# A change to a kernel

A Trainium2 kernel in raw Bass. Each change is traced through the code before it is run; then its result is given, and at the end why.

## The inputs

From the reference program:

~~~python
D_MODEL = 1024
BATCH = 1
SEQ = 256
DEPTH = 2
GRID_W = 64
CTX_LEN = 256
N_EVEN = (DEPTH + 1) // 2
N_ODD = DEPTH // 2
C_HYENA = D_MODEL // 2
C_NA = D_MODEL - C_HYENA
NA_HEAD_DIM = 32
NA_HEADS = C_NA // NA_HEAD_DIM
NA_WIN_R = 8
NA_WIN_C = 16
NA_QB = 16
NA_BAND = NA_QB + NA_WIN_C
HYENA_ORDER = 2
HYENA_SHORT = 3
HYENA_EMB = 33
HYENA_BANDS = (HYENA_EMB - 1) // 2
HYENA_FILTER_HID = 64
HYENA_FAST_DECAY = 0.3
HYENA_SLOW_DECAY = 1.5
HYENA_TARGET = 1e-2
F_GROUPS = 4
D_FF = 2816
N_EXPERTS = 8
TOP_K = 2
D_FF_EXPERT = 3584
N_MOD = 6
EPS = 1e-6
NEG_INF = -1e30
N_MIXERS = 2
N_RET = (DEPTH + 1) // 2
N_S5 = DEPTH // 2
RET_HEADS = 4
RET_DK = D_MODEL // RET_HEADS
RET_DV = 2 * RET_DK
RET_QK = RET_HEADS * RET_DK
RET_V = RET_HEADS * RET_DV
RET_PROJ = 2 * RET_QK + 2 * RET_V
RET_CHUNK = 128
ROPE_BASE = 10000.0
S5_GROUP = 16
S5_GROUPS = D_MODEL // S5_GROUP
S5_STATE = 64
DT_MIN = 1e-3
DT_MAX = 1e-1
CONV_W = 3
_drawn_inputs = setup_inputs
def setup_inputs(seed=0):
    out = dict(first_inputs(seed))
    for name, value in second_inputs(seed + 1).items():
        if name != "x":
            out[name + "_2"] = value
    return out
def setup_inputs(seed=0):
    import zlib
    import numpy as np
    out = dict(_drawn_inputs(seed))
    spreads = {}
    factors = {'hy_f_b1': 2.96,
     'hy_f_b2': 3.605,
     'na_rpb': 4.767,
     's5_lam_re_2': 64.0,
     's5_log_dt_2': 120.672,
     's5_b_re_2': 192.016,
     's5_b_im_2': 23.382,
     's5_c_re_2': 172.856,
     's5_c_im_2': 25.269,
     'ffn_conv_b_2': 5.171,
     'final_norm_g_2': 22.693,
     'hy_f_freq': 3.258,
     's5_lam_im_2': 5.511,
     'hy_short_b': 2.702,
     'b_router': 2.708}
    for name, (base, spread) in spreads.items():
        noise = np.random.default_rng([zlib.crc32(name.encode()), seed]).standard_normal(out[name].shape)
        drawn = base * np.exp(spread * noise) if base else spread * noise
        out[name] = __import__('jax').numpy.asarray(drawn.astype(out[name].dtype))
    for name, factor in factors.items():
        out[name] = (out[name] * factor).astype(out[name].dtype)
    return out
~~~

## The kernel

This version passes the check below. Parts that the changes do not touch are left out, as marked.

~~~python
import math
from contextlib import ExitStack
import numpy as np
import concourse.bass as bass
from concourse import mybir
F32 = mybir.dt.float32
F32R = mybir.dt.float32r
I32 = mybir.dt.int32
U32 = mybir.dt.uint32
ACT = mybir.ActivationFunctionType
ALU = mybir.AluOpType
AX = mybir.AxisListType
P = 128
D = 1024
KD = D // P
SEQ = 256
TT = SEQ // P
EPS = 1e-6
NEG = -1e30
BANK = 512
# ... lines 21 to 26 left out
GRID_W = 64
GRID_R = SEQ // GRID_W
WIN_R, WIN_C = 8, 16
RPB_R, RPB_C = 2 * WIN_R - 1, 2 * WIN_C - 1
# ... lines 31 to 36 left out
RET_HEADS = 4
RET_DK = 256
# ... lines 39 to 53 left out
    def step(self, ins, sem=None):
        sem = sem or self.own
        self.n[sem.name] = self.n.get(sem.name, 0) + 1
        ins.then_inc(sem, 1)
        return sem, self.n[sem.name]
    def link(self, ins, sem=None):
        self.eng.wait_ge(*self.step(ins, sem))
# ... lines 61 to 63 left out
    def link(self, ins):
        self.n += 1
        ins.then_inc(self.own, 1)
        self.eng.wait_ge(self.own, self.rnd * self.per + self.n)
class Stream:
    def __init__(self, items, landed, done, earlier, done_earlier):
        self.items, self.landed, self.done = items, landed, done
        self.earlier, self.done_earlier = earlier, done_earlier
        self.first = {}
        for i, it in enumerate(items):
# ... lines 74 to 76 left out
    def wait_done(self, eng, i):
        eng.wait_ge(self.done, self.done_earlier + i + 1)
ADA_GROUPS = N_MOD * D // TILE
def ada_tiles(a, w, g):
    return [(f"ada{a}_{g}", w[P * k:P * (k + 1), TILE * g:TILE * (g + 1)], 1) for k in range(KD)]
def col_tile(name, w, j):
    return (name, w[:, 256 * j:256 * (j + 1)], 8)
def half_tiles(name, w, col):
    return [(name, w[BANK * h:BANK * (h + 1), col:col + BANK], 4) for h in range(2)]
# ... lines 86 to 91 stand in the diff
    order = []
    for c in range(MOE_STEPS):
        for name, chunk in (("w1", c), ("w2", c - 2), ("w3", c)):
            if 0 <= chunk < MOE_CHUNKS:
# ... lines 96 to 124 left out
    first = [t for t in order if t[1] != "w2" and t[2] == 0]
    return sorted(first, key=lambda t: t[0], reverse=True) + order[len(first):]
def build(nc, A, out):
    with ExitStack() as ctx:
# ... lines 129 to 131 left out
        def sem(name):
            if name not in sems:
                sems[name] = ctx.enter_context(nc.semaphore(name))
            return sems[name]
# ... lines 136 to 156 left out
        ri, wu, wd = A["ret_w_in_2"][0], A["ffn_w_up_2"], A["ffn_w_down_2"]
        def conv_ffn_tiles(layer):
            tiles = []
            for j in range(FF // 256):
# ... lines 161 to 167 stand in the diff
        items += ada_tiles(3, wb[1], 0)
        items += conv_ffn_tiles(0)
        items += [col_tile("s5_in", A["s5_w_in_2"][0], j) for j in range(4)]
        items += ada_tiles(3, wb[1], 1) + ada_tiles(3, wb[1], 2)
        items += row_tiles("glu", A["s5_w_glu_2"][0])
        items += conv_ffn_tiles(1)
        sbm = Stream(items, [sem(f"landed_b{i}") for i in range(RING)], sem("tiles_done"), [0] * RING, moe_first)
        ring = sb("ring", [P, RING, TILE])
        ring_at = nc.sbuf_base - 4 * RING * TILE
        X = sb("X", [P, TT, D])
        h_at = nc.sbuf_base
        H = sb("H", [P, TT, D])
        HT = sb("HT", [P, KD, SEQ])
        ht_at = nc.sbuf_base - 4 * KD * SEQ
        ad_at = nc.sbuf_base
        AD = sb("AD", [P, N_MOD * D])
        G = sb("G", [P, D])
# ... lines 185 to 193 left out
        arena_at = nc.sbuf_base
        arena = sb("arena", [P, ARENA])
        PS = [ctx.enter_context(nc.psum_tensor(f"bank{i}", [P, BANK], F32)) for i in range(8)]
        def at(off, *shape, parts=P):
            n = int(np.prod(shape))
            assert off + n <= ARENA
            v = arena[0:parts, off:off + n]
            names = "abcd"[:len(shape)]
            if len(shape) > 1:
                v = v.rearrange(f"p ({' '.join(names)}) -> p {' '.join(names)}",
                                **{k: s for k, s in zip(names[1:], shape[1:])})
            return v
# ... lines 206 to 209 left out
        def bank(i, a=None):
            return PS[i][:, :] if a is None else PS[i][:, :].rearrange("p (a b) -> p a b", a=a)
# ... lines 212 to 226 left out
        bn6 = small[:, 104:116].rearrange("p (t s) -> p t s", t=2)
        bn2 = small[:, 116:120].rearrange("p (t s) -> p t s", t=2)
# ... lines 229 to 236 left out
        QT = at(3072, 4, SEQ)
# ... lines 238 to 301 left out
        RET_TILES = 2 * RET_HEADS
        HID_FFN, HID_CF = 0, [FF // 256, 2 * (FF // 256)]
        GAIN_USES = {"ffn": 2, "four": 3, "moe": 4, "fin0": 5, "fin1": 9}
        def parts(name, at_byte, off, *shape):
            return nc.alloc_sbuf_tensor_at(name, [P, *shape], F32R, offset=at_byte + 4 * off)
# ... lines 307 to 318 left out
        MHTH = [parts(f"hidden_high{i}", arena_at, 8192 + 512 * i, 4, P) for i in range(2)]
        MHTL = [parts(f"hidden_low{i}", arena_at, 9216 + 512 * i, 4, P) for i in range(2)]
# ... lines 321 to 325 left out
        XGH = parts("tokens_high", ad_at, 0, KD, P)
        XGL = parts("tokens_low", ad_at, D, KD, P)
# ... lines 328 to 338 left out
        CUR = at(17280, 4, TT)
# ... lines 340 to 389 left out
        HT_HIGH = {"ret_qk": parts("ret_ht_high", arena_at, 16640, KD, SEQ)}
        for name in ("ffn_up", "cf_up0", "cf_up1"):
            HT_HIGH[name] = parts(f"ht_high_{name}", arena_at, 8192, KD, SEQ)
        HT_LOW = parts("ht_low", h_at, 0, KD, SEQ)
        HID_HIGH = parts("hid_high", arena_at, 0, FF_CHUNKS, SEQ)
        HID_LOW = [parts("hid_low0", arena_at, 10240, 16, SEQ), parts("hid_low1", ht_at, 0, FF_CHUNKS - 16, SEQ)]
        def high_of(part, n):
            if part == "ret_qk" and n >= RET_IN_HALVES:
                return RET_OUT_HIGH[n % 4][:, :]
            ring_of = RET_HIGH if part == "ret_qk" else UP_HIGH
            return ring_of[n % 4 if part == "cf_up0" and n >= UP_HALVES else n % len(ring_of)][:, :]
        def low_of(i, q):
            return RING_LOW[:, i % RING, HALF * q:HALF * q + HALF]
# ... lines 403 to 406 left out
        def ret_halves(first, last):
            return [(2 * (i - 2) + h, i, h) for i in range(first, last) for h in range(2)]
        def ret_out_halves(j):
            return [(RET_IN_HALVES + 2 * j + h, sbm.first["ret_out"] - sbm.first["ret_qk"] + j, h) for h in range(2)]
# ... lines 411 to 423 left out
        assert [t[1:] for t in pair_list if t[0] == "H"] == moe_tiles
# ... lines 425 to 512 left out
        def moe_tensor(pe, mod_rows):
# ... lines 514 to 550 left out
            pe.wait_ge(sem("modr_ready"), 8)
# ... lines 552 to 745 left out
            def wide(j, p, r, g):
                def main(kind, c, q):
                    half = half_of(kind, c, q)
                    w_high, w_low = WH[half % SPLIT], WL[half % SPLIT]
                    pe.wait_ge(sem("w_lo"), j * HALVES + (half + 1))
                    for m in range(2):
                        if kind == "w2":
                            high, low, k, b = MHTH[c % 2], MHTL[c % 2], q, 4 + m
                            first, last = c == 0 and q == 0, c == MOE_CHUNKS - 1 and q == 3
                        else:
                            high, low, k, b = XGH, XGL, 2 * q + m, 0 if kind == "w1" else 1
# ... lines 757 to 763 left out
                    quarter_part(kind, c, h, pair_at["H", kind, c, h], XGX, MHTX, XW1, XW3, XSUM).then_inc(sem("tile_used"), 1)
# ... lines 765 to 832 left out
        def moe_scalar(act, ch):
# ... lines 834 to 881 left out
                    tile_wait(act, g, mid_at["H", "w1", s, block_tiles(s) - 1])
# ... lines 883 to 888 left out
                        tile_wait(act, g, mid_at["H", "w2", s - 2, block_tiles(s - 2) - 1])
# ... lines 890 to 901 left out
            def wide(j, p, r, g):
                def split(kind, c, first=0, last=4):
                    for q in range(first, last):
                        half = half_of(kind, c, q)
# ... lines 906 to 919 left out
                def hidden_high(c):
# ... lines 921 to 923 left out
                    act.activation(MHTL4[c % 2], YW3, ACT.Copy).then_inc(sem("hid_turned"), 1)
# ... lines 925 to 944 left out
        def moe_vector(dve, ch, mod_ready):
# ... lines 946 to 1035 left out
            def pick(lk, light, heavy):
# ... lines 1037 to 1039 left out
                for t in range(TT):
                    where, gate = CUR[:, 0, t:t + 1], CUR[:, 1, t:t + 1]
# ... lines 1042 to 1044 left out
                    where, gate = CUR[:, 2, t:t + 1], CUR[:, 3, t:t + 1]
# ... lines 1046 to 1056 left out
            def tokens_low(r):
                dve.wait_ge(sem("xg_high"), r + 1)
                dve.tensor_tensor(out=XGL[:, 0:4, :], in0=bank(0, 4), in1=XGH[:, 0:4, :], op=ALU.subtract)
                dve.tensor_tensor(out=XGL[:, 4:8, :], in0=bank(1, 4), in1=XGH[:, 4:8, :], op=ALU.subtract).then_inc(sem("heavy_x"), 1)
# ... lines 1061 to 1128 left out
            def wide(j, p, r, g):
                def split(kind, c, first=0, last=4):
                    for q in range(first, last):
                        half = half_of(kind, c, q)
                        i = moe_first + pair_at["H", kind, c, q // 2]
                        dve.wait_ge(sem("w_high"), j * HALVES + (half + 1))
                        dve.tensor_tensor(out=WL[half % SPLIT][:, :], in0=slot(i)[:, HALF * (q % 2):HALF * (q % 2) + HALF],
                                          in1=WH[half % SPLIT][:, :], op=ALU.subtract).then_inc(sem("w_lo"), 1)
# ... lines 1137 to 1152 left out
                for c in range(1, MOE_STEPS):
# ... lines 1154 to 1161 left out
                    elif c < MOE_CHUNKS:
# ... lines 1163 to 1171 left out
                for n in range(2):
                    c = slice(BANK * n, BANK * n + BANK)
                    dve.tensor_tensor(out=YE[:, c], in0=bank(4 + n), in1=ada_part(5)[:, c], op=ALU.mult)
                tile_wait(dve, g, pair_at["H", "w2", MOE_CHUNKS - 1, 1])
# ... lines 1176 to 1183 left out
        RT = at(0, RET_HEADS, 384)
        RCOS, RSIN = at(1536, SEQ), at(1792, SEQ)
        RM = [at(2048 + 512 * i, 2, SEQ) for i in range(2)]
        QR = at(3072, 2 * RET_HEADS, SEQ)
# ... lines 1188 to 1200 stand in the diff
        RXT = at(15360, BANK)
        UT = at(0, KD, SEQ)
        SBR, SBI = at(2048, KD, 2, P), at(9728, KD, 2, P)
        CFR, CFI, NCFR = at(4096, S5_TILES, 32), at(11776, S5_TILES, 32), at(12800, S5_TILES, 32)
# ... lines 1205 to 1209 left out
        def in_modr(off, *shape):
            names = "abc"[:len(shape)]
            v = MODR[:, :, :].rearrange("p g n -> p (g n)")[:, off:off + int(np.prod(shape))]
# ... lines 1213 to 1217 left out
        SU = spare[:, D + BANK:D + BANK + P]
# ... lines 1219 to 1223 left out
        def s5_step(i):
            t, pair = divmod(i, S5_PAIRS)
# ... lines 1226 to 1229 left out
        GLS = [at(off, BANK) for off in (5120, 18432)]
        GLT = at(17920, BANK)
        def b2_pool(pool, ch, gain, mod_bias):
            pool.wait_ge(sem("x_ready"), 4)
            pool.dma_start(RT, A["t_ret"]).then_inc(sem("ret_landed"), 16)
# ... lines 1235 to 1241 left out
            for k in range(6):
# ... lines 1243 to 1250 left out
                pool.tensor_tensor(out=c1, in0=c1, in1=a, op=ALU.subtract)
# ... lines 1252 to 1269 left out
                pool.tensor_tensor(out=SQ[b][1], in0=SW[i % 4], in1=sin, op=ALU.mult).then_inc(sem("s5_s"), 1)
            gain("fin1", A["final_norm_g_2"])
        def ret_turn_evac(act, ch, h):
            for t in range(TT):
# ... lines 1274 to 1285 stand in the diff
            if step == 0:
                dve.wait_ge(sem("s5_dt"), 1)
                tt(th, lam_im, dt, ALU.mult)
# ... lines 1289 to 1292 left out
            elif step == 1:
                to_period(EA[:, 2], EA[:, 0], EA[:, 1], 0, sem("s5_arg"))
            elif step == 2:
                to_period(EA[:, 3], EA[:, 0], EA[:, 1], 1, sem("s5_arg"))
        def s5_vector(dve, ch, tt, ts, stt, to_period, take_columns, normalise, turn_evac_cols, mod_ready, mod_here):
# ... lines 1298 to 1316 left out
            tt(fi, t0, t1, ALU.subtract)
            tt(fi, fi, den, ALU.mult)
            dve.wait_ge(sem("s5_table"), 6)
            for h in range(2):
                tiles = slice(16 * h, 16 * h + 16)
# ... lines 1322 to 1334 left out
            stt(CFI, CTMP[0], -1.0, CFI, ALU.mult, ALU.subtract, sem("s5_c"))
            tt(CFR, CFR, CTMP[1], ALU.subtract, sem("s5_c"))
            ts(NCFR, CFR, -1.0, None, ALU.mult, s=sem("s5_c"))
            def skip_term(g):
# ... lines 1339 to 1344 left out
                stt(SU, UT[:, q, P * t:P * t + P], s5_d[:, q:q + 1], PS[2 + g % 2][:, 0:P], ALU.mult, ALU.add, sem("s5_du"))
# ... lines 1346 to 1354 left out
            for i in range(S5_STEPS):
                t, q, half, j = s5_step(i)
# ... lines 1357 to 1427 left out
        def _(pool):
# ... lines 1429 to 1447 left out
            def bias_load(gi):
                t, h0 = gi // 4, 4 * (gi % 4)
                for rr in range(2):
                    for h in range(4):
                        off = ((h0 + h) * RPB_R + WIN_R - 1 - (2 * t + rr)) * RPB_C + WIN_C - GRID_W
# ... lines 1453 to 1482 left out
        def _(pe):
# ... lines 1484 to 1504 left out
            def mod_rows(st, a, g, first, last, b):
                for k in range(first, last):
                    i = st.first[f"ada{a}_{g}"] + k
                    st.need(pe, i)
                    for j in range(4):
                        mm = pe.matmul(PS[b][32 * j:32 * j + 32, :], CB[:, k, :], slot(i)[:, BANK * j:BANK * (j + 1)],
                                       start=k == 0, stop=k == KD - 1)
                    mm.then_inc(st.done, 1)
            def mod_spread(a, g, which, b=0):
                pe.wait_ge(sem("modr_ready"), 3 * a + g + 1)
# ... lines 1515 to 1517 left out
            def mod_taken(which):
                act_n, dve_n = mod_evacs(which)
                pe.wait_ge(sem("mod_act"), act_n)
                pe.wait_ge(sem("mod_dve"), dve_n)
# ... lines 1522 to 1528 left out
            def split_ready(part, n):
                pe.wait_ge(sem("up_low"), SPLIT_BASE[part] + n + 1)
            def split_columns(part, i, n, b):
                pe.wait_ge(sem("ht_low"), 2 * SPLIT_PARTS.index(part) + 2)
                split_ready(part, n + 1)
                for m in range(2):
                    o, c = PS[b][:, SEQ * m:SEQ * m + SEQ], slice(P * m, P * m + P)
                    for k in range(KD):
                        high = high_of(part, n + k // 4).rearrange("p (k n) -> p k n", k=4)[:, k % 4, c]
                        low = low_of(i, k // 4).rearrange("p (k n) -> p k n", k=4)[:, k % 4, c]
# ... lines 1539 to 1544 left out
            def three_products(o, x_high, x_low, w_high, w_low, start, stop):
                pe.matmul(o, x_low, w_high, start=start, stop=False)
                pe.matmul(o, x_high, w_high, start=False, stop=False)
                return pe.matmul(o, x_high, w_low, start=False, stop=stop)
            def split_rows_out(st, part, hid_base):
                base = st.first[SPLIT_DOWN[part]]
                for j in range(FF // 256):
# ... lines 1552 to 1554 left out
                    for t in range(TT):
                        tok = slice(P * t, P * t + P)
# ... lines 1557 to 1563 left out
                    mm.then_inc(st.done, 1)
            def rows_out(st, name, lhs, tiles, wait=None):
                base = st.first[name]
                for j in range(tiles):
# ... lines 1568 to 1579 left out
                    mm.then_inc(st.done, 1)
            def gated_ffn(st, up, down, hid_base, third=None):
                base = st.first[up]
                for j in range(FF // 256):
# ... lines 1584 to 1587 left out
                    for s in range(2):
                        i = base + 2 * j + s
                        if j == 0:
                            st.need(pe, i)
                            columns(st, i, s, HT).then_inc(st.done, 1)
                        else:
                            split_columns(up, i, 4 * (j - 1) + 2 * s, 2 * (j % 2) + s).then_inc(st.done, 1)
# ... lines 1595 to 1635 left out
            for j in range(6):
# ... lines 1637 to 1642 left out
                columns(sa, base + j, j % 4, HT).then_inc(sa.done, 1)
# ... lines 1644 to 1651 left out
            for j in range(2):
                sa.need(pe, base + j)
                columns(sa, base + j, 4 + j, HT).then_inc(sa.done, 1)
            base = sa.first["k_in"]
            for j in range(2):
# ... lines 1657 to 1662 left out
                columns(sa, base + j, 7 if j == 0 else 1, HCT).then_inc(sa.done, 1)
            base = sa.first["v_in"]
            pe.wait_ge(sem("qkv_ready"), 2)
            for h in range(2):
# ... lines 1667 to 1673 left out
                mm.then_inc(sa.done, 1)
# ... lines 1675 to 1725 left out
            pe.wait_ge(sem("modr_ready"), 3)
# ... lines 1727 to 1751 left out
                    pe.wait_ge(sem("x_part"), 3 * addition + 1)
# ... lines 1753 to 1770 left out
            for t in range(TT):
                for g in range(4):
                    b = 4 * t + g
                    if b == 4:
                        pe.wait_ge(sem("modr_ready"), 5)
# ... lines 1776 to 1779 left out
            mod_rows(sa, 1, 2, 0, KD, 4)
            pe.wait_ge(sem("four_ab_act"), 4)
            pe.wait_ge(sem("four_ab_dve"), 4)
            for f in range(KD):
                if f == 2:
                    pe.wait_ge(sem("modr_ready"), 6)
                    mod_spread(1, 1, 0, 4)
                if f == 6:
                    mod_taken((1, 1))
                    mod_spread(1, 2, 0, 4)
                g, half = f // 2, f % 2
                for s in range(4):
                    t, im = s % 2, s // 2
                    mm = pe.matmul(PS[f // 2][:, SEQ * half:SEQ * half + SEQ],
                                   FAB[:, t, g, SEQ * im + P * half:SEQ * im + P * half + P], FOL[:, im, t, :],
                                   start=s == 0, stop=s == 3)
                if half:
                    mm.then_inc(sem("four_feat"), 1)
            mod_taken((1, 2))
# ... lines 1799 to 1802 left out
            moe_tensor(pe, mod_rows)
            mod_spread(2, 0, 1)
            mod_taken((2, 0))
# ... lines 1806 to 1808 left out
            base = sbm.first["ret_qk"]
            for j in range(RET_TILES):
# ... lines 1811 to 1813 left out
                    mod_spread(2, 1, 1, 4)
                if j < 2:
                    sbm.need(pe, base + j)
# ... lines 1817 to 1842 stand in the diff
                    pe.wait_ge(sem("ret_decayed"), h - 1)
                for k in range(2):
                    pe.matmul(PS[b][:, 0:SEQ], KR[:, 2 * h + k, 0:P], QR[:, 2 * h + k, :], start=k == 0, stop=k == 1)
# ... lines 1846 to 1880 stand in the diff
                elif j == 6:
                    pe.wait_ge(sem("ott_low"), 2 * RET_HEADS)
                    mod_spread(2, 2, 1)
                split_ready("ret_qk", RET_IN_HALVES + 2 * j + 1)
                for t in range(TT):
                    tok = slice(P * t, P * t + P)
                    for k, n in ROWS_FINAL if final else ROWS_ORDER:
                        c = slice(BANK * n, BANK * n + BANK)
                        mm = three_products(bank(4 + 2 * t + n), OTT_HIGH[:, 2 * j + k, tok], ott_low(2 * j + k)[:, tok],
                                            high_of("ret_qk", RET_IN_HALVES + 2 * j + k)[:, c], low_of(base + j, k)[:, c],
# ... lines 1891 to 1893 left out
                mm.then_inc(sbm.done, 1)
            rows_behind(sbm, 3, 0, 3, 0, 3)
            mod_taken((2, 2))
# ... lines 1897 to 1901 left out
            mod_taken((3, 0))
# ... lines 1903 to 1906 left out
            for j in range(4):
                sbm.need(pe, base + j)
                columns(sbm, base + j, 4 + j, HT).then_inc(sbm.done, 1)
# ... lines 1910 to 1912 left out
            def s5_in(i):
                t, q, half, j = s5_step(i)
                rows = slice(64 * half, 64 * half + 64)
                if i >= 2:
                    pe.wait_ge(sem("s5_w"), i - 1)
                for s, v in enumerate((SBR, SBI)):
# ... lines 1919 to 1922 left out
            def s5_out(i):
                t, q, half, j = s5_step(i)
# ... lines 1925 to 1969 left out
            for k in range(KD):
# ... lines 1971 to 1978 left out
                mm.then_inc(sbm.done, 1)
# ... lines 1980 to 1983 left out
        def _(act):
            ch = Chain(act, sem("act_chain"))
            def input_stats(x, landed, scratch, deviation):
                act.wait_ge(sem(landed), 16)
                for t in range(TT):
                    ch.link(act.activation(scratch[:, t, :], x[:, t, :], ACT.Square, accum_out=ss[:, t:t + 1]))
                    ch.step(act.activation(deviation[:, t:t + 1], ss[:, t:t + 1], ACT.Sqrt, scale=1.0 / D, bias=eps), sem("norm_std"))
            def mod_evac(which, first, b=0):
                act.wait_ge(sem("mod_spread"), spread_at(which))
                for j in range(4 if which in BY_ACT else 2):
                    ch.step(act.activation(first[:, BANK * j:BANK * (j + 1)], bank(b + j), ACT.Copy), sem("mod_act"))
            def norm_stats(x, count=None, addition=None, part="x_part"):
                ch.step(act.activation(ss[:, 2:3], eps, ACT.Sqrt))
                for t in range(TT):
# ... lines 1998 to 2012 left out
                    ch.step(act.activation(std[:, t:t + 1], ss[:, t:t + 1], ACT.Sqrt, scale=1.0 / D, bias=bias), sem("norm_std"))
# ... lines 2014 to 2022 left out
            def turn_evac(name, dst, b=0):
                i = TURN[name]
                for t in range(TT):
                    act.wait_ge(sem("norm_turned"), 4 * i + 2 * t + 1)
                    ch.step(act.activation(dst[:, 0:4, P * t:P * t + P], bank(b + 2 * t, 4), ACT.Copy), sem("ht_act"))
            def tokens_high(part):
                for side in ("ht_act", "ht_dve"):
                    act.wait_ge(sem(side), 2 * (TURN[TURN_OF[part]] + 1))
                for h in range(2):
                    act.activation(HT_HIGH[part][:, 4 * h:4 * h + 4, :], HT[:, 4 * h:4 * h + 4, :], ACT.Copy).then_inc(sem("ht_high"), 1)
            def weights_high(st, part, halves, room):
                base = st.first[part]
                for n, tile, q in halves:
                    if q == 0:
                        st.need(act, base + tile)
                        if n >= room:
                            st.wait_done(act, base + tile - room // 2)
                    act.activation(high_of(part, n), slot(base + tile)[:, HALF * q:HALF * q + HALF], ACT.Copy).then_inc(sem("up_high"), 1)
            def gated_ffn(st, up, hid_base, conv=None, spread=None, beside=None):
                def room(d):
                    return 4 if up == "cf_up0" and d >= 2 else 8
                def hidden_high(j):
                    act.wait_ge(sem("hid_taken"), hid_base + j + 1)
                    act.activation(HID_HIGH[:, 2 * j:2 * j + 2, :], SIL[j % 2], ACT.Copy).then_inc(sem("hid_top"), 1)
                base = st.first[up]
                for j in range(FF // 256):
# ... lines 2049 to 2063 left out
                    if conv is None:
                        ch.step(act.activation(SIL[j % 2], bank(b, 2), ACT.Silu), sem("silu_done"))
                    else:
# ... lines 2067 to 2071 left out
                        ch.step(act.activation(SIL[j % 2], GC[j % 2], ACT.Silu), sem("silu_done"))
# ... lines 2073 to 2086 left out
            ch.step(act.activation(csil, vec[:, 0:24], ACT.Silu), sem("c_silu"))
# ... lines 2088 to 2095 left out
            for i in range(4):
                act.wait_ge(sem("ks_done"), i + 1)
                ch.step(act.activation(KS[:, 0, i, :], bank(4 + i), ACT.Copy), sem("ks_ready"))
# ... lines 2099 to 2102 left out
            for i in range(4, 8):
                act.wait_ge(sem("ks_done"), i + 1)
                ch.step(act.activation(KS[:, 1, i % 4, :], bank(i), ACT.Copy), sem("ks_ready"))
# ... lines 2106 to 2116 left out
            for j in range(2):
                sa.wait_done(act, base + j)
                for m in range(2):
                    src = PS[4 + j][:, SEQ * m:SEQ * m + SEQ].rearrange("p (r c) -> p r c", c=GRID_W)
                    dst = QT[:, 2 * j + m, :].rearrange("p (r c) -> p r c", c=GRID_W)[:, :, ::-1]
# ... lines 2122 to 2124 left out
            for j in range(2):
                sa.wait_done(act, base + j)
                for s, dst in enumerate((KT, KCT)):
                    ch.step(act.activation(dst[:, 2 * j:2 * j + 2, :], bank((6 if j == 0 else 0) + s, 2), ACT.Copy), sem("qkv_ready"))
            sa.wait_done(act, sa.first["v_in"] + 1)
            for s in range(4):
                ch.step(act.activation((V if s < 2 else VC)[:, s % 2, :], bank(2 + s), ACT.Copy), sem("qkv_ready"))
            for o in range(2):
                for t in range(TT):
                    act.wait_ge(sem("hy_turned"), 2 * o + t + 1)
                    ch.step(act.activation(VT[:, t, :], bank(t), ACT.Copy), sem("hy_vt"))
# ... lines 2136 to 2142 left out
            for it in range(TT * HEADS):
# ... lines 2144 to 2148 left out
                ch.step(act.activation(backwards(NPT[it % 2]), PS[2 + it % 2][:, :].rearrange("p (r c) -> p r c", c=GRID_W), ACT.Copy), sem("na_pt"))
                if it >= TT * HEADS - 2:
                    t = it - (TT * HEADS - 2)
                    act.wait_ge(sem("na_o_turned"), t + 1)
                    ch.step(act.activation(backwards(NF[:, t]), PS[t][:, :].rearrange("p (r c) -> p r c", c=GRID_W), ACT.Copy), sem("na_factor"))
# ... lines 2154 to 2160 left out
            for i in range(0, 8, 2):
                act.wait_ge(sem("four_feat"), i + 1)
                ch.step(act.activation(FAB[:, i // 4, i % 4, :], bank(i), ACT.Copy), sem("four_ab_act"))
            for f in range(4):
# ... lines 2165 to 2167 left out
                ch.step(act.activation(FYT[:, 2 * f:2 * f + 2, :], bank(f, 2), ACT.Copy), sem("four_ab_act"))
# ... lines 2169 to 2173 left out
            mod_evac((2, 0), AD[:, 0:2 * D])
            norm_stats(X, 4)
            turn_evac_cols("ret")
            tokens_high("ret_qk")
            weights_high(sbm, "ret_qk", ret_halves(2, 4), 4)
            act.wait_ge(sem("ret_arg"), 1)
            ch.step(act.activation(RSIN, RANG[2], ACT.Sin), sem("ret_table"))
            act.wait_ge(sem("ret_arg"), 2)
            ch.step(act.activation(RCOS, RANG[3], ACT.Sin), sem("ret_table"))
            weights_high(sbm, "ret_qk", ret_halves(4, 5), 4)
# ... lines 2184 to 2205 stand in the diff
                weights_high(sbm, "ret_qk", ret_out_halves(j), 4)
            mod_evac((2, 2), ada_part(4))
            norm_stats(X, 5, 3)
            turn_evac_cols("cf0")
            def s5_trig(step):
# ... lines 2211 to 2213 left out
                elif step == 3:
# ... lines 2215 to 2223 left out
            for j in range(4):
                sbm.wait_done(act, base + j)
                ch.step(act.activation(UT[:, 2 * j:2 * j + 2, :], bank(4 + j, 2), ACT.Copy), sem("s5_u"))
            def state_ends(first, last):
                for i in range(first, min(last, S5_PAIRS)):
                    act.wait_ge(sem("s5_w"), i + 1)
                    ends = SW[i % 4].rearrange("p s (m n) -> p s m n", m=2)[:, :, :, P - 1]
                    act.activation(S5_END[:, :, 2 * i:2 * i + 2], ends, ACT.Copy).then_inc(sem("s5_end"), 1)
            for g in range(TT * KD):
                t, q = divmod(g, KD)
# ... lines 2234 to 2236 left out
                if g in (2, 6):
                    mod_evac((3, 1 + g // 4), AD[:, 2 * D * (1 + g // 4):2 * D * (2 + g // 4)], 4)
# ... lines 2239 to 2249 left out
        def _(dve):
            ch = Chain(dve, sem("dve_chain"))
            link = ch.link
            def tt(out, a, b, op, s=None):
                link(dve.tensor_tensor(out=out, in0=a, in1=b, op=op), s)
# ... lines 2255 to 2259 left out
            def stt(out, a, sc, b, op0, op1, s=None):
                link(dve.scalar_tensor_tensor(out=out, in0=a, scalar=sc, in1=b, op0=op0, op1=op1), s)
# ... lines 2262 to 2280 left out
            def scale_shift(name, x, shift, gain=G[:, :], dev=std, inv=rinv):
                for t in range(TT):
# ... lines 2283 to 2285 left out
                    stt(H[:, t, :], x[:, t, :], inv[:, t:t + 1], gain, ALU.mult, ALU.mult, sem("gain_used") if t == TT - 1 else None)
                    tt(H[:, t, :], H[:, t, :], shift, ALU.add, sem("norm_h"))
            def turn_evac(name, dst, b=0):
                i = TURN[name]
                for t in range(TT):
                    dve.wait_ge(sem("norm_turned"), 4 * i + 2 * t + 2)
                    link(dve.tensor_copy(dst[:, 4:8, P * t:P * t + P], bank(b + 2 * t + 1, 4)), sem("ht_dve"))
            def take_columns(name, how, o=PS[3]):
                dve.wait_ge(sem("cols_turned"), COL_NORMS.index(name) + 1)
                link(dve.tensor_copy(SHIFT_COLS, o[:, 8:16]))
                if how == "load":
                    link(dve.tensor_copy(GIVEN_COLS, o[:, 16:24]))
                    stt(GAIN_COLS, o[:, 0:8], 1.0, GIVEN_COLS, ALU.add, ALU.mult, sem("gain_used"))
# ... lines 2299 to 2312 left out
            def mod_ready(st, a, g, b):
                st.wait_done(dve, st.first[f"ada{a}_{g}"] + KD - 1)
                dve.wait_ge(*((sem("mod_bias"), (192, 384, 448 if g == 0 else 576)[a - 1]) if a else (sem("bias_landed"), 128)))
                tt(mod_row(a, g), mod_row(a, g), bank(b), ALU.add, sem("modr_ready"))
# ... lines 2317 to 2322 left out
            def mod_gain(g, gain):
                dve.wait_ge(sem("mod_spread"), g + 1)
                for j in range(2):
                    c = slice(BANK * j, BANK * (j + 1))
                    stt(gain[:, c], bank(2 + j), 1.0, gain[:, c], ALU.add, ALU.mult, sem("mod_dve"))
# ... lines 2328 to 2337 left out
            def tokens_low(part):
                for side in ("ht_act", "ht_dve"):
                    dve.wait_ge(sem(side), 2 * (TURN[TURN_OF[part]] + 1))
                for h in range(2):
                    k = slice(4 * h, 4 * h + 4)
                    dve.wait_ge(sem("ht_high"), 2 * SPLIT_PARTS.index(part) + h + 1)
                    dve.tensor_tensor(out=HT_LOW[:, k, :], in0=HT[:, k, :], in1=HT_HIGH[part][:, k, :], op=ALU.subtract).then_inc(sem("ht_low"), 1)
            def weights_low(st, part, halves):
                base = st.first[part]
                for n, tile, q in halves:
                    dve.wait_ge(sem("up_high"), SPLIT_BASE[part] + n + 1)
                    dve.tensor_tensor(out=low_of(base + tile, q), in0=slot(base + tile)[:, HALF * q:HALF * q + HALF],
                                      in1=high_of(part, n), op=ALU.subtract).then_inc(sem("up_low"), 1)
# ... lines 2351 to 2506 left out
            mod_ready(sa, 1, 2, 4)
# ... lines 2508 to 2514 left out
            moe_vector(dve, ch, mod_ready)
            dve.wait_ge(sem("gain_landed"), 16 * (GB_LOADS["fin0"] + 1))
            for t in range(TT):
                inverse_rms("fin0", t)
                stt(X[:, t, :], X[:, t, :], rinv[:, t:t + 1], G[:, :], ALU.mult, ALU.mult, sem("x_ready") if t else sem("x_first"))
# ... lines 2520 to 2528 left out
            tokens_low("ret_qk")
            weights_low(sbm, "ret_qk", ret_halves(2, 4))
            dve.wait_ge(sem("ret_table"), 2)
            base = sbm.first["ret_qk"]
            for j in range(RET_TILES):
                dst = (QR if j < 4 else KR)[:, 2 * (j % 4):2 * (j % 4) + 2, :]
# ... lines 2535 to 2537 left out
                tt(RM[0], bank(j % 2, 2), over(RCOS, 2), ALU.mult)
                tt(RM[1], bank(j % 2, 2), over(RSIN, 2), ALU.mult, sem("rot_done"))
                tt(dst[:, 0, :], RM[0][:, 0, :], RM[1][:, 1, :], ALU.subtract)
# ... lines 2541 to 2573 stand in the diff
            mod_evac((2, 2), ada_part(5))
            mod_here((2, 2))
            add_to_x(3, sbm, sbm.first["ret_out"] + 7, ada_part(2), RXT)
            take_columns("cf0", "scale")
# ... lines 2578 to 2582 left out
            s5_vector(dve, ch, tt, ts, stt, to_period, take_columns, normalise, turn_evac_cols, mod_ready, mod_here)
# ... lines 2584 to 2588 left out
            for t in range(TT):
                inverse_rms("fin1", t)
                stt(H[:, t, :], X[:, t, :], rinv[:, t:t + 1], G[:, :], ALU.mult, ALU.mult, sem("out_ready") if t else None)
def shape_tables():
# ... lines 2593 to 2601 left out
    decay = np.exp(-t * deltas[None, :]).astype(f32)
    tab["t_decay"] = decay.reshape(2, P, CH).transpose(1, 0, 2)
# ... lines 2604 to 2629 left out
    half = RET_DK // 2
# ... lines 2631 to 2683 left out
~~~

## The check

Each version is built for the chip and then run in the instruction-level simulator with its race detector on. The run must end, and the outputs must be finite and agree with the reference within bounds. A version can fail by a data race, a semaphore race, a deadlock, NaN or inf, wrong values, a read of memory that it has not written, or a refusal by the build. The simulator fills memory that was never written with NaN and refuses most reads of bytes that still belong to an earlier tile.

## Change 1, to the kernel above

~~~diff
--- before.py
+++ after.py
@@ -86,6 +86,7 @@
 def row_tiles(name, w):
     rows = TILE * P // w.shape[1]
     return [(name, w[rows * j:rows * (j + 1), :], rows // P) for j in range(w.shape[0] // rows)]
+VG_ORDER = [n for h in range(RET_HEADS) for n in (h, RET_HEADS + h)]
 MOE_CHUNKS = FFE // BANK
 MOE_STEPS = MOE_CHUNKS + 2
 def moe_order():
@@ -161,7 +162,7 @@
                 tiles += [col_tile(f"cf_up{layer}", wu[layer], FF // 256 + j), col_tile(f"cf_up{layer}", wu[layer], j)]
             return tiles + row_tiles(f"cf_down{layer}", wd[layer])
         items = [col_tile("ret_qk", ri, j) for j in range(8)]
-        for n in range(8):
+        for n in VG_ORDER:
             items += half_tiles("ret_vg", ri, 2048 + BANK * n)
         items += ada_tiles(2, wb[0], 2)
         items += row_tiles("ret_out", A["ret_w_out_2"][0])
@@ -1188,13 +1189,14 @@
         KR = at(5120, 2 * RET_HEADS, SEQ)
         RV = at(7168, TT, RET_HEADS, RET_DV)
         SG = at(11264, TT, RET_HEADS, RET_DV)
-        RS = [at(15360 + 384 * i, 384) for i in range(2)]
-        OTT_HIGH = parts("ret_o_high", arena_at, 16640, 4 * RET_HEADS, SEQ)
-        OTT_LOW = [parts("ret_o_low0", h_at, 0, KD, SEQ), parts("ret_o_low1", ht_at, 0, KD, SEQ)]
+        RS = [at(1536 + 384 * i, 384) for i in range(RET_HEADS)]
+        OTT_HIGH = parts("ret_o_high", arena_at, 3072, 4 * RET_HEADS, SEQ)
+        OTT_LOW = [parts(f"ret_o_low{h}", base, off, 4, SEQ) for h, (base, off) in
+                   enumerate(((ht_at, 0), (arena_at, 9216), (arena_at, 7168), (ht_at, D)))]
         def ott_low(c):
-            return OTT_LOW[c // KD][:, c % KD, :]
+            return OTT_LOW[c // 4][:, c % 4, :]
         def ret_turn_bank(h, t):
-            return t if h == RET_HEADS - 1 else 4 + t
+            return t if h == RET_HEADS - 1 else 6 + t
         RPOS = at(7168, SEQ).bitcast(I32)
         RANG = [at(7424 + 256 * i, SEQ) for i in range(4)]
         INVF = at(8448, 1)
@@ -1274,12 +1276,10 @@
                 act.wait_ge(sem("ret_turned"), 2 * h + t + 1)
                 ch.step(act.activation(OTT_HIGH[:, 4 * h:4 * h + 4, P * t:P * t + P], bank(ret_turn_bank(h, t), 4), ACT.Copy), sem("ott_ready"))
         def ret_turn_low(dve, h):
-            low = OTT_LOW[4 * h // KD]
-            k = 4 * h % KD
             for t in range(TT):
                 tok = slice(P * t, P * t + P)
                 dve.wait_ge(sem("ott_ready"), 2 * h + t + 1)
-                dve.tensor_tensor(out=low[:, k:k + 4, tok], in0=bank(ret_turn_bank(h, t), 4), in1=OTT_HIGH[:, 4 * h:4 * h + 4, tok],
+                dve.tensor_tensor(out=OTT_LOW[h][:, :, tok], in0=bank(ret_turn_bank(h, t), 4), in1=OTT_HIGH[:, 4 * h:4 * h + 4, tok],
                                   op=ALU.subtract).then_inc(sem("ott_low"), 1)
         def s5_angles(step, dve, tt, ts, to_period):
             dt, th, lrdt, t0 = (SP[:, i, :] for i in (0, 1, 2, 10))
@@ -1817,26 +1817,6 @@
                     columns(sbm, base + j, j % 2, HT).then_inc(sbm.done, 1)
                 else:
                     split_columns("ret_qk", base + j, 2 * (j - 2), j % 2).then_inc(sbm.done, 1)
-            base = sbm.first["ret_vg"]
-            for n in range(8):
-                if n >= 2:
-                    pe.wait_ge(sem("vg_ready"), 2 * (n - 1))
-                if n == 1:
-                    mod_taken((2, 1))
-                for h in range(2):
-                    i = base + 2 * n + h
-                    half = 2 * (RET_TILES - 2 + 2 * n + h)
-                    split_ready("ret_qk", half + 1)
-                    for t in range(TT):
-                        tok = slice(P * t, P * t + P)
-                        for k in range(4):
-                            c = slice(BANK * (k % 2), BANK * (k % 2) + BANK)
-                            mm = three_products(bank(2 + 2 * (n % 2) + t), HT_HIGH["ret_qk"][:, 4 * h + k, tok], HT_LOW[:, 4 * h + k, tok],
-                                                high_of("ret_qk", half + k // 2)[:, c], low_of(i, k // 2)[:, c],
-                                                h + k == 0, h == 1 and k == 3)
-                    mm.then_inc(sbm.done, 1)
-            pe.wait_ge(sem("rot_out"), RET_TILES)
-            pe.wait_ge(sem("vg_ready"), 16)
             def ret_scores(h):
                 b = 6 + h % 2
                 if h >= 2:
@@ -1846,35 +1826,61 @@
                 for k in range(2):
                     mm = pe.matmul(PS[b][:, SEQ:SEQ + P], KR[:, 2 * h + k, P:SEQ], QR[:, 2 * h + k, P:SEQ], start=k == 0, stop=k == 1)
                 mm.then_inc(sem("ret_scored"), 1)
+            def ret_out_of(h):
+                pe.wait_ge(sem("ret_decayed"), h + 1)
+                pe.wait_ge(sem("vg_ready"), 2 * (2 * h + 1))
+                if h:
+                    pe.wait_ge(sem("ret_var"), 2 * h)
+                s = RS[h]
+                pe.matmul(bank(0), s[:, 0:P], RV[:, 0, h, :], start=True, stop=True)
+                pe.matmul(bank(1), s[:, P:2 * P], RV[:, 0, h, :], start=True, stop=False)
+                pe.matmul(bank(1), s[:, 2 * P:3 * P], RV[:, 1, h, :], start=False, stop=True).then_inc(sem("ret_o"), 1)
             def ret_turn(h):
                 pe.wait_ge(sem("ret_gated"), 2 * (h + 1))
+                if h == 0:
+                    pe.wait_ge(sem("ret_decayed"), RET_HEADS)
                 for t in range(TT):
                     if h >= 1:
                         pe.wait_ge(sem("ott_low"), 2 * (h - 1) + t + 1)
-                    elif t == 1:
-                        pe.wait_ge(sem("modr_ready"), 9)
                     for q in range(4):
                         mm = pe.transpose(PS[ret_turn_bank(h, t)][:, P * q:P * q + P], SG[:, t, h, P * q:P * q + P], ident[:, :])
                     mm.then_inc(sem("ret_turned"), 1)
-            ret_scores(0)
-            for h in range(RET_HEADS):
-                if h + 1 < RET_HEADS:
-                    ret_scores(h + 1)
-                pe.wait_ge(sem("ret_decayed"), h + 1)
-                if h >= 2:
-                    pe.wait_ge(sem("ret_var"), 2 * (h - 1))
-                s = RS[h % 2]
-                pe.matmul(bank(2 * (h % 2)), s[:, 0:P], RV[:, 0, h, :], start=True, stop=True)
-                pe.matmul(bank(2 * (h % 2) + 1), s[:, P:2 * P], RV[:, 0, h, :], start=True, stop=False)
-                pe.matmul(bank(2 * (h % 2) + 1), s[:, 2 * P:3 * P], RV[:, 1, h, :], start=False, stop=True).then_inc(sem("ret_o"), 1)
-                if h < 2:
-                    mod_rows(sbm, 2, 2, 4 * h, 4 * h + 4, 5)
-                if h >= 1:
-                    ret_turn(h - 1)
+            base = sbm.first["ret_vg"]
+            for p in range(8):
+                if p >= 2:
+                    pe.wait_ge(sem("vg_ready"), 2 * (p - 1))
+                if p == 1:
+                    mod_taken((2, 1))
+                    pe.wait_ge(sem("rot_out"), RET_TILES)
+                    ret_scores(0)
+                    ret_scores(1)
+                for h in range(2):
+                    i = base + 2 * p + h
+                    half = 2 * (RET_TILES - 2 + 2 * p + h)
+                    if h:
+                        if p == 2:
+                            ret_scores(2)
+                            ret_scores(3)
+                        if p >= 3 and p % 2:
+                            ret_turn((p - 3) // 2)
+                        if p % 2:
+                            ret_out_of((p - 1) // 2)
+                    split_ready("ret_qk", half + 1)
+                    for t in range(TT):
+                        tok = slice(P * t, P * t + P)
+                        for k in range(4):
+                            c = slice(BANK * (k % 2), BANK * (k % 2) + BANK)
+                            mm = three_products(bank(2 + 2 * (p % 2) + t), HT_HIGH["ret_qk"][:, 4 * h + k, tok], HT_LOW[:, 4 * h + k, tok],
+                                                high_of("ret_qk", half + k // 2)[:, c], low_of(i, k // 2)[:, c],
+                                                h + k == 0, h == 1 and k == 3)
+                    mm.then_inc(sbm.done, 1)
+            pe.wait_ge(sem("vg_ready"), 14)
+            mod_rows(sbm, 2, 2, 0, KD, 2)
             base = sbm.first["ret_out"]
             for j in range(8):
                 final = j == 7
                 if j == 0:
+                    pe.wait_ge(sem("vg_ready"), 16)
                     pe.wait_ge(sem("ott_low"), 2 * (RET_HEADS - 1))
                 elif j == 2:
                     ret_turn(RET_HEADS - 1)
@@ -2184,22 +2190,36 @@
             mod_evac((2, 1), ada_part(2), 4)
             weights_high(sbm, "ret_qk", ret_halves(5, RET_TILES + 1), 4)
             base = sbm.first["ret_vg"]
-            for n in range(8):
-                weights_high(sbm, "ret_qk", ret_halves(RET_TILES + 2 * n + 1, min(RET_TILES + 2 * n + 3, RET_TILES + 16)), 4)
-                sbm.wait_done(act, base + 2 * n + 1)
+            def vg_evac(p):
+                sbm.wait_done(act, base + 2 * p + 1)
+                h, gate = divmod(p, 2)
                 for t in range(TT):
-                    dst = (RV if n < 4 else SG)[:, t, n % 4, :]
-                    ch.step(act.activation(dst, bank(2 + 2 * (n % 2) + t), ACT.Copy if n < 4 else ACT.Silu), sem("vg_ready"))
-            for h in range(RET_HEADS):
+                    dst = (SG if gate else RV)[:, t, h, :]
+                    ch.step(act.activation(dst, bank(2 + 2 * (p % 2) + t), ACT.Silu if gate else ACT.Copy), sem("vg_ready"))
+            def ret_deviation(h):
                 act.wait_ge(sem("ret_var"), 2 * h + 1)
                 ch.step(act.activation(gstd, bn2[:, :, 1], ACT.Sqrt, bias=eps), sem("ret_std"))
-                if h >= 1:
-                    ret_turn_evac(act, ch, h - 1)
+            def ret_scale(h):
                 act.wait_ge(sem("ret_var"), 2 * h + 2)
                 for t in range(TT):
                     ch.step(act.activation(SG[:, t, h, :], SG[:, t, h, :], ACT.Identity, scale=grstd[:, t:t + 1]), sem("ret_gated"))
-                if h >= 2:
-                    weights_high(sbm, "ret_qk", ret_out_halves(h - 2), 4)
+            for p in range(8):
+                weights_high(sbm, "ret_qk", ret_halves(RET_TILES + 2 * p + 1, RET_TILES + 2 * p + 2), 4)
+                if p:
+                    vg_evac(p - 1)
+                if p >= 2 and p % 2 == 0:
+                    ret_deviation(p // 2 - 1)
+                if p < 7:
+                    weights_high(sbm, "ret_qk", ret_halves(RET_TILES + 2 * p + 2, RET_TILES + 2 * p + 3), 4)
+                if p >= 2 and p % 2 == 0:
+                    ret_scale(p // 2 - 1)
+                if p >= 3 and p % 2:
+                    ret_turn_evac(act, ch, (p - 3) // 2)
+            weights_high(sbm, "ret_qk", ret_out_halves(0), 1000)
+            vg_evac(7)
+            ret_deviation(RET_HEADS - 1)
+            weights_high(sbm, "ret_qk", ret_out_halves(1), 1000)
+            ret_scale(RET_HEADS - 1)
             weights_high(sbm, "ret_qk", ret_out_halves(2), 4)
             ret_turn_evac(act, ch, RET_HEADS - 1)
             for j in range(3, 8):
@@ -2541,33 +2561,42 @@
                 tt(dst[:, 1, :], RM[1][:, 0, :], RM[0][:, 1, :], ALU.add, sem("rot_out"))
                 if j >= 2:
                     weights_low(sbm, "ret_qk", ret_halves(j + 2, j + 3))
-            weights_low(sbm, "ret_qk", ret_halves(RET_TILES + 2, RET_TILES + 16))
-            for h in range(RET_HEADS):
-                def decay(h):
-                    dve.wait_ge(sem("ret_scored"), h + 1)
-                    if h >= 2:
-                        dve.wait_ge(sem("ret_o"), h - 1)
-                    tt(RS[h % 2], PS[6 + h % 2][:, 0:384], RT[:, h, :], ALU.mult, sem("ret_decayed"))
-                if h == 0:
-                    decay(0)
-                if h + 1 < RET_HEADS:
-                    decay(h + 1)
-                else:
-                    weights_low(sbm, "ret_qk", ret_out_halves(0))
-                if h == 1:
-                    mod_ready(sbm, 2, 2, 5)
+            def decay(h):
+                dve.wait_ge(sem("ret_scored"), h + 1)
+                tt(RS[h], PS[6 + h % 2][:, 0:384], RT[:, h, :], ALU.mult, sem("ret_decayed"))
+            def ret_variance(h):
                 dve.wait_ge(sem("ret_o"), h + 1)
                 for t in range(TT):
-                    link(dve.bn_stats(bn6[:, t, :], bank(2 * (h % 2) + t)))
+                    link(dve.bn_stats(bn6[:, t, :], bank(t)))
                     link(dve.bn_aggr(bn2[:, t, :], bn6[:, t, :]), sem("ret_var") if t else None)
+            def ret_gate(h):
+                dve.wait_ge(sem("vg_ready"), 2 * (2 * h + 2))
                 for t in range(TT):
-                    stt(SG[:, t, h, :], bank(2 * (h % 2) + t), bn2[:, t, 0:1], SG[:, t, h, :], ALU.subtract, ALU.mult)
+                    stt(SG[:, t, h, :], bank(t), bn2[:, t, 0:1], SG[:, t, h, :], ALU.subtract, ALU.mult)
                 dve.wait_ge(sem("ret_std"), h + 1)
                 link(dve.reciprocal(grstd, gstd), sem("ret_var"))
-                if h:
-                    ret_turn_low(dve, h - 1)
-            for j in range(1, 3):
-                weights_low(sbm, "ret_qk", ret_out_halves(j))
+            for p in range(8):
+                if p:
+                    weights_low(sbm, "ret_qk", ret_halves(RET_TILES + 2 * p + 1, RET_TILES + 2 * p + 2))
+                if p == 1:
+                    decay(0)
+                    decay(1)
+                if p >= 2 and p % 2 == 0:
+                    ret_gate(p // 2 - 1)
+                if p < 7:
+                    weights_low(sbm, "ret_qk", ret_halves(RET_TILES + 2 * p + 2, RET_TILES + 2 * p + 3))
+                if p == 2:
+                    decay(2)
+                    decay(3)
+                if p >= 3 and p % 2:
+                    ret_turn_low(dve, (p - 3) // 2)
+                if p % 2:
+                    ret_variance((p - 1) // 2)
+            weights_low(sbm, "ret_qk", ret_out_halves(0))
+            ret_gate(RET_HEADS - 1)
+            weights_low(sbm, "ret_qk", ret_out_halves(1))
+            mod_ready(sbm, 2, 2, 2)
+            weights_low(sbm, "ret_qk", ret_out_halves(2))
             ret_turn_low(dve, RET_HEADS - 1)
             for j in range(3, 8):
                 weights_low(sbm, "ret_qk", ret_out_halves(j))
~~~

### Trace

1. Hunks in diff order.
- `VG_ORDER = [0,4,1,5,2,6,3,7]` interleaves value and gate tiles in the `ret_vg` stream.
- `RS` becomes four buffers at arena 1536..3072. `OTT_HIGH` moves from 16640 to 3072..7168. `OTT_LOW` becomes four [4,256] parts: HT first half, arena 9216..10240, arena 7168..8192, HT second half. Turn banks become 6,7, and 0,1 for head 3.
- `ret_turn_low` indexes `OTT_LOW[h]`.
- PE: scores (banks 6,7), outputs (banks 0,1) and turns move inside the vg loop. `mod_rows` moves to bank 2 after it.
- ACT and DVE: one tile per half-step, with head work between. `ret_out_halves(0)` and `(1)` use room 1000.

2. Stream mapping. Pair p takes tiles 8+2p and 9+2p from `ret_qk`. Columns are 2048+512n, so p=0 is value head 0, p=1 is gate head 0 (column 4096), and p=7 is gate head 3. `h, gate = divmod(p, 2)` sends them to `RV[h]` and `SG[h]`. The mapping agrees.

3. Are weight halves complete and in order? ACT has done tiles through 8 by `ret_halves(5, RET_TILES + 1)`. Then p=0 gives 9 and 10, p=1 gives 11 and 12, and p=7 gives 23. DVE does tile 9 at j=7, skips it at p=0, and takes 10, then 11, 12, up to 23. Each n appears once in ascending order, so `up_high` and `up_low` counts match. `room=4` makes tile 12 wait for tile 10 done, which protects its high slots.

4. First trips for a cycle. PE p0 needs low 8 and 9, and both can be made. ACT high 10 waits for tile 8. PE p1 waits `rot_out` 8, which DVE gives before low 9, then issues scores 0 and 1 in banks 6 and 7 after `mod_taken((2, 1))`. DVE: low 11, `decay(0)`, `decay(1)`, low 12. ACT: high 11, `vg_evac(0)` (`vg_ready`=2), high 12 after tile 10. PE h=1 then runs `ret_out_of(0)`: `ret_decayed`>=1, `vg_ready`>=2. Tile 10 precedes this wait, so high 12 and low 12 do not block it. DVE `ret_variance(0)` follows.

5. Trip p=2. ACT: high 13, `vg_evac(1)` (`vg_ready`=4), deviation after `ret_var` 1, high 14 after tile 12, scale after `ret_var` 2. DVE: low 13, `ret_gate(0)` needing `vg_ready` 4 and `ret_std` 1, low 14, `decay(2)`, `decay(3)`. PE: tile 12, `ret_scores(2)` needing `ret_decayed` 1, `ret_scores(3)` needing 2, tile 13. Nothing circular. The decay waits protect banks 6 and 7.

6. Middle trip p=3. PE tile 14, then `ret_turn(0)`: `ret_gated` 2 and `ret_decayed` 4. The latter also frees banks 6 and 7. `ret_out_of(1)` needs `vg_ready` 6 from `vg_evac(2)` and `ret_var` 2, after `ret_gate(0)` read banks 0 and 1. ACT reaches `ret_turn_evac(0)` after high 16, which needs only tile 14. DVE `ret_turn_low(0)` needs `ott_ready` 1 and 2, then `ret_variance(1)` needs `ret_o` 2. The same pattern holds at p=5: `vg_ready` 10, `ret_var` 4, `ott_low` 1 and 2.

7. Last trips. At p=7 ACT does high 23, `vg_evac(6)` (`vg_ready`=14), then evacuates head 2. PE `ret_turn(2)` needs `ret_gated` 6; `ret_out_of(3)` needs `vg_ready` 14 and `ret_var` 6. `mod_rows` in bank 2 waits 14, so pair 6 has left banks 2 and 3; pair 7 holds banks 4 and 5. Could ACT's `ret_out_halves(0)` stall on a full ring? The ada tiles before it are released by `mod_rows`, which never needs `vg_evac(7)`. With room 4, the first output half would wait for an ada tile; `if n >= room` skips this at room 1000. No cycle.

8. Output phase. j=0 waits `vg_ready` 16 and `ott_low` 6, which frees banks 4 to 7. ACT high out(2) waits for output tile 0; PE j=0 needs only low out(0), made before `ret_gate(3)`. At j=2 `ret_turn(3)` waits `ret_gated` 8; the gate has read banks 0 and 1 by then. j=6 waits `ott_low` 8 before reading chunks 12..15. The removed `modr_ready` 9 wait belonged to bank 5; `mod_spread` itself waits 3·2+2+1=9, covering bank 2.

9. Small statistics. Does `bn2` get overwritten under ACT? `ret_gate(h)` waits `ret_std` h+1 before the next variance on DVE. `grstd` is rewritten only after `ret_std` h+2, an ACT instruction queued after `ret_scale(h)`. The Trainium skill's "PSUM" page calls the ScalarE queue strict FIFO, but issue order alone is not the fence. `ch.step` increments on completion; `ret_turn` and the `ret_std` sequence use the same counted stream.

10. `RS` over `RCOS`, `RSIN`, `RM` at 1536..3072: their readers are the linked DVE rotations, all finished before `decay(0)`. Four separate buffers need no `ret_o` wait. `RT` ends at 1536.

11. `OTT_HIGH` head 0 at 3072..4096 covers Q heads 0 and 1, and head 3 covers K heads 2 and 3. `pe.wait_ge(sem("ret_decayed"), RET_HEADS)` precedes the first turn, so all scores have finished reading Q and K. The old place, 16640, would have hit live `HT_HIGH`.

12. `OTT_LOW[1]` at 9216..10240 is `RV[:,1,0:2]`; `OTT_LOW[2]` at 7168..8192 is `RV[:,0,0:2]`. Their writes follow `ret_turned` of heads 1 and 2, behind `ret_out_of(0)` and `(1)` on PE. TensorE matmuls complete in program order, per the Trainium skill's "TensorE: Matmul & The Clock Gate". Heads 2 and 3 lie at 8192..9216 and 10240..11264, untouched. HT's readers are the first two columns and the high/low split, all earlier. `HT_LOW` lies in H, which no output part now uses.

13. Does anything else live at 3072..7168 during output? `RET_OUT_HIGH` is the open case: four parts whose definition is left out. ACT writes slots 0 and 1 right after p=7 without a done wait, so they must be disjoint from `OTT_HIGH` and from the live `RET_HIGH`. The printed lines do not settle this. The S5 tables at 2048 and 4096 overlap `HID_HIGH`, so their use comes after the first conv FFN. Pool's own waits are left out as well.

14. Operands: DVE and ACT read PSUM and write SBUF, no instruction has two PSUM tensor inputs, and F32R parts are written before PE reads them. Legal.

15. Weighing: every printed count, bank and alias closes. The riskiest new access is `OTT_HIGH` over Q and K, closed by the `ret_decayed` 4 wait. The remaining risk is a data race or wrong values if `RET_OUT_HIGH`, not printed, shares the new place. The forecast is a pass with that reservation.

Verdict before the run: it passes the check (chance of passing: 66 in 100).

### Result

The version passed the check. It also gave the right result on a Trainium2 chip.

## Why change 1 passed

A near version failed with a data race:

~~~text
RaceCondition: Single-core race (core 0)
WRITE(H) without proper synchronization with prior op READ(ret_o_low3_92) which is PE instruction #8261, but this WRITE is only synchronized with PE instructions through #8254.
Prior Instruction I-10235 :  PE Matmult out=[dt.float32@bank7_set:[[512, 128], [1, 512]]] in=[dt.float32r@ret_out_high2_77_set+512:[[1024, 128], [1, 512]], dt.float32r@ret_o_low3_92_set+640:[[1024, 128], [1, 128]]] start_tensor_calc=False stop_tensor_calc=False tile_size=(128, 128) tile_position=(0, 0) 
[cut]
~~~

From that version to this one:

~~~diff
--- before.py
+++ after.py
@@ -1193,5 +1193,5 @@
         OTT_HIGH = parts("ret_o_high", arena_at, 3072, 4 * RET_HEADS, SEQ)
         OTT_LOW = [parts(f"ret_o_low{h}", base, off, 4, SEQ) for h, (base, off) in
-                   enumerate(((ht_at, 0), (ht_at, D), (arena_at, 7168), (h_at, 0)))]
+                   enumerate(((ht_at, 0), (arena_at, 9216), (arena_at, 7168), (ht_at, D)))]
         def ott_low(c):
             return OTT_LOW[c // 4][:, c % 4, :]
~~~

The easiest place to break was the end of life of `OTT_LOW[3]`. Output tile j=7 reads chunks 14 and 15, both head 3, while the `cf0` norm is already starting. The near version kept head 3 at `(h_at, 0)`, so its bytes were `H`. Its message names exactly this: `WRITE(H)` against PE #8261 reading `ret_o_low3_92`, ordered only through #8254. The offset +640 is 2·256+128, that is chunk 14, second token tile, into bank 7. The writer is not named; likely it is the scalar engine's first-token-tile write of the next norm, released once earlier banks are finished.

This version uses `(ht_at, D)`. `HT` is next refilled from transposed `H` (`HID_LOW[1]`, also at `ht_at`, belongs to the FFN after it): the printed `turn_evac` waits `norm_turned`, and those transposes, in left-out lines, likely follow the output matmuls on PE. The Trainium skill's TensorE page says matmuls complete in program order. The `cf0` form, `turn_evac_cols`, is left out, so that link is likely. Head 1 moved to arena 9216, freeing `HT`'s second half.

The old kernel also kept chunks 8 to 15 in `HT`; its `H` part held chunks 0 to 7, last read at j=3. The deciding rule, that a write must be ordered after the last read of its bytes, comes from the message.

The trace in hindsight. Steps 4 to 8 decided it by recounting the new order; they recount correctly. The riskiest point was missed: step 12 checks what precedes the `OTT_LOW` writes, not which write of `H` or `HT` follows the j=7 reads.

Step 15's "every printed count, bank and alias closes" is therefore too wide: that alias was not closed. Step 9's "use the same counted stream" is false: `ret_turn` waits `ret_gated` and `ott_low`, while `ret_std` is a separate semaphore with its own count.

Step 13 rested on the left-out `RET_OUT_HIGH`; the pass settles that doubt for the simulator, and the correct chip result agrees.

To carry over. When a change moves a buffer onto other storage, check the next writer of that storage against the buffer's last read, as well as what occupied it before. Here `H` is rewritten at the start of the next norm, and `HT` likely only after its transposes.
